# Two layers of stick-breaking attention, retention and memory attention with gates

A Trainium2 kernel in raw Bass, and a series of changes to it. Each change is traced through the code, then its result is given.

The kernel runs in phases: a prologue that builds the rotary table and the memory keys and values, then for each layer `project`, `mix` and `emit`, which pass their results through DRAM tensors. Inside a phase each engine has its own instruction stream, and hand-placed semaphores order the engines and the transfers. `mix` cuts the causal attention into units of one tile, one head and up to 512 keys, and each unit moves through stages 0 to `FOLD` while retention work and the value transposes are slotted between units by `SIDE`. Tile inputs alternate between two slots by `t % 2`, while `k_st` keeps the keys of the whole sequence. `Phase.__exit__` closes the block, clears the phase's semaphores and places an all-engine barrier.

## The inputs

The reference program's inputs, by name, type and shape:

~~~text
x: float32 [1, 2048, 1024]
mem: float32 [1, 256, 1024]
positions: int32 [1, 2048]
norm_g: float32 [2, 1024]
w_in: float32 [2, 1024, 3584]
w_out: float32 [2, 1024, 1024]
mem_norm_g: float32 [2, 1024]
w_mem_kv: float32 [2, 1024, 512]
mem_q_norm_g: float32 [2, 64]
mem_k_norm_g: float32 [2, 64]
ret_norm_g: float32 [2, 384]
~~~

## The kernel

This version passes the check below. Parts that the changes do not touch are left out, as marked.

~~~python
from contextlib import ExitStack
import numpy as np
import concourse.bass as bass
from concourse import mybir
F32 = mybir.dt.float32
F32R = mybir.dt.float32r
BF16 = mybir.dt.bfloat16
I32 = mybir.dt.int32
ALU = mybir.AluOpType
ACT = mybir.ActivationFunctionType
AX = mybir.AxisListType
P = 128
D_MODEL = 1024
SEQ = 2048
DEPTH = 2
HD = 64
SB_HEADS, RET_HEADS, MEM_HEADS = 6, 6, 4
MEM_TOKENS = 256
IN_WIDTH = (4 * SB_HEADS + 4 * RET_HEADS + 2 * MEM_HEADS) * HD
EPS = 1e-6
ROPE_BASE = 10000.0
KC = D_MODEL // P
TILES = SEQ // P
SPAN = 512
SPANS = SEQ // SPAN
NBLK = IN_WIDTH // P
SBP, RETP, MEMP = SB_HEADS // 2, RET_HEADS // 2, MEM_HEADS // 2
_SB, _RET, _MEM = 0, 4 * SBP, 4 * SBP + 4 * RETP
ORDER = list(range(_SB, _SB + 2 * SBP))
RETQ = len(ORDER)
ORDER += range(_RET, _RET + 2 * RETP)
SBV = len(ORDER)
ORDER += range(_SB + 2 * SBP, _SB + 3 * SBP)
RETV = len(ORDER)
ORDER += range(_RET + 2 * RETP, _RET + 3 * RETP)
MEMQ = len(ORDER)
# ... lines 37 to 40 left out
KINDS = (("split", 0, RETQ), ("rotate", RETQ, SBV), ("plain", SBV, GATE0), ("gate", GATE0, NBLK))
MIXP = SBP + RETP
ALLP = MIXP + MEMP
C_ID, C_MASK, C_AVG = 0, P, 2 * P
C_DEC = 3 * P
C_QD = C_DEC + RET_HEADS * P
C_KD = C_QD + RETP * P
C_CD = C_KD + RET_HEADS
C_FREQ = C_CD + RETP
C_SIGN = C_FREQ + 1
C_ALL = C_SIGN + 1
# ... lines 52 to 68 left out
def wide(ap, n):
    return ap.unsqueeze(2).broadcast_to([ap.shape[0], ap.shape[1], n])
def build(nc, x, mem, positions, norm_g, w_in, w_out, mem_norm_g, w_mem_kv, mem_q_norm_g, mem_k_norm_g,
          ret_norm_g, consts, out):
    proj = nc.dram_tensor("proj", (NBLK * P, SEQ), F32, kind="Internal").ap()
    proj_lo = nc.dram_tensor("proj_lo", (RETQ * P, SEQ), F32, kind="Internal").ap()
    mixed = nc.dram_tensor("mixed", (MIXP * P, SEQ), F32, kind="Internal").ap()
    rotary = nc.dram_tensor("rotary", (2 * P, SEQ), F32, kind="Internal").ap()
    mem_k = nc.dram_tensor("mem_k", (DEPTH, P, MEMP * MEM_TOKENS), F32, kind="Internal").ap()
    mem_v = nc.dram_tensor("mem_v", (DEPTH, P, 2 * MEM_HEADS * HD), F32, kind="Internal").ap()
    x_in = x.rearrange("b s d -> (b s) d")
    x_run = out.rearrange("b s d -> (b s) d")
    with ExitStack() as ctx:
        cst = ctx.enter_context(nc.sbuf_tensor("cst", [P, C_ALL], F32))
# ... lines 83 to 88 left out
class Phase:
# ... lines 90 to 95 left out
    def sb(self, name, shape, dt=F32):
        return self.stack.enter_context(self.nc.sbuf_tensor(f"{self.name}_{name}", shape, dt))
    def ps(self, name, shape):
        return self.stack.enter_context(self.nc.psum_tensor(f"{self.name}_{name}", shape, F32))
    def sem(self, name):
        s = self.stack.enter_context(self.nc.semaphore(f"{self.name}_{name}"))
        self.sems.append(s)
        return s
    def block(self):
        return self.inner.enter_context(self.nc.Block())
    def __exit__(self, *e):
        self.inner.__exit__(*e)
        if e[0] is None:
            for s in self.sems:
                self.nc.sync.sem_clear(s)
            self.nc.all_engine_barrier()
        self.stack.__exit__(*e)
def prologue(nc, cst, x_in, x_run, mem, positions, mem_norm_g, w_mem_kv, gq, gk, consts, rotary, mem_k, mem_v):
    MT = MEM_TOKENS // P
    KV = 2 * MEM_HEADS * HD
    KW = MEM_HEADS * HD
    NV = DEPTH * MT * MEM_HEADS
    with Phase(nc, "pro") as ph:
# ... lines 119 to 151 left out
        def _(sp):
            sp.dma_start(m_rows[:, :, :], mem[0].rearrange("(m p) d -> p m d", p=P)).then_inc(mem_in, 16)
            sp.dma_start(cst[:, :], consts).then_inc(cst_in, 16)
            for l in range(DEPTH):
                sp.dma_start(w_kv[:, l, :, :], w_mem_kv[l].rearrange("(c p) n -> p c n", p=P)).then_inc(w_loaded[l], 16)
                sp.dma_start(m_g[:, l, :], mem_norm_g[l].rearrange("(c p) -> p c", p=P),
                             allow_slow_non_contiguous=True).then_inc(g_in, 16)
            sp.dma_start(pos_i[:, :], positions.broadcast_to([P, SEQ])).then_inc(pos_in, 16)
            for l in range(DEPTH):
                for half in range(2):
                    for i, g in enumerate((gq, gk)):
                        sp.dma_start(qk_g[half * HD:(half + 1) * HD, i, l:l + 1],
                                     g[l].rearrange("(d o) -> d o", o=1)).then_inc(qk_in, 16)
            for i in range(2):
                sp.wait_ge(table_ready, i + 1)
                sp.dma_start(rotary[i * P:(i + 1) * P, :], table[:, i, :]).then_inc(table_stored, 16)
            sp.wait_ge(out_ready, 1)
            sp.dma_start(mem_v.rearrange("l p n -> p l n"), v_out[:, :, :, :].rearrange("p l m n -> p l (m n)")).then_inc(stored, 16)
            sp.wait_ge(out_ready, DEPTH + 1)
            sp.dma_start(mem_k.rearrange("l p n -> p l n"), k_out[:, :, :]).then_inc(stored, 16)
            sp.wait_ge(table_stored, 32)
            sp.wait_ge(stored, 32)
            sp.wait_ge(x_copied, 16 * 4)
        @block.gpsimd
        def _(pool):
            pool.wait_ge(mem_in, 16)
            for i in range(4):
                rows = slice(i * SEQ // 4, (i + 1) * SEQ // 4)
                pool.dma_start(x_run[rows, :], x_in[rows, :]).then_inc(x_copied, 16)
        @block.scalar
        def _(act_e):
            nc.scalar.preload_act_table_set("natural_log_exp_and_others")
            act_e.wait_ge(mem_in, 16)
            for m in range(MT):
                if m:
                    act_e.wait_ge(sq_ready, m)
                nc.scalar.activation(junk[:, :], m_rows[:, m, :], ACT.Square, accum_out=var[:, m:m + 1]).then_inc(sq_ready, 1)
            act_e.wait_ge(var_ready, 1)
            nc.scalar.activation(t[:, 0:MT], var[:, 0:MT], ACT.Ln).then_inc(act, 1)
            act_e.wait_ge(act, 1)
            nc.scalar.activation(y[:, 0:MT], t[:, 0:MT], ACT.Exp, scale=-0.5).then_inc(root_ready, 1)
            act_e.wait_ge(ang_ready, 1)
            nc.scalar.activation(table[:, 0, :], rest[:, :], ACT.Sin).then_inc(table_ready, 1)
            act_e.wait_ge(ang_ready, 2)
            nc.scalar.activation(table[:, 1, :], turns[:, :], ACT.Sin, scale=cst[:, C_SIGN:C_SIGN + 1]).then_inc(table_ready, 1)
            nc.scalar.preload_act_table_set("natural_log_exp_and_others")
            for k in range(DEPTH * MT):
                act_e.wait_ge(kv_ready, k + 1)
                nc.scalar.activation(ksq[:, k, :], ps_kv[:, k, 0:KW], ACT.Square).then_inc(sq_ready, 1)
            act_e.wait_ge(var_ready, 2)
            nc.scalar.activation(t[:, MT:MT + NV], var[:, MT:MT + NV], ACT.Ln).then_inc(act, 1)
            act_e.wait_ge(act, 2)
            nc.scalar.activation(y[:, MT:MT + NV], t[:, MT:MT + NV], ACT.Exp, scale=-0.5).then_inc(root_ready, 1)
        @block.tensor
        def _(pe):
            pe.wait_ge(cst_in, 16)
            pe.wait_ge(rows_ready, MT)
            for c in range(KC):
                for m in range(MT):
                    k = c * MT + m
                    mm = nc.tensor.transpose(ps_t[:, k // 4, (k % 4) * P:(k % 4 + 1) * P], m_rows[:, m, c * P:(c + 1) * P],
                                             cst[:, C_ID:C_ID + P])
            mm.then_inc(turned, 1)
            for l in range(DEPTH):
                pe.wait_ge(cols_ready, l + 2)
                pe.wait_ge(w_loaded[l], 16)
                for m in range(MT):
                    for c in range(KC):
                        mm = nc.tensor.matmul(ps_kv[:, l * MT + m, :], mg_cols[:, l, c, m * P:(m + 1) * P], w_kv[:, l, c, :],
                                              start=c == 0, stop=c == KC - 1)
                    mm.then_inc(kv_ready, 1)
            pe.wait_ge(kn_ready, 1)
            for l in range(DEPTH):
                for p in range(MEMP):
                    for m in range(MT):
                        mm = nc.tensor.transpose(ps_t[:, l, (p * MT + m) * P:(p * MT + m + 1) * P], kn[:, l * MT + m, p * P:(p + 1) * P],
                                                 cst[:, C_ID:C_ID + P])
                mm.then_inc(k_turned, 1)
# ... lines 230 to 295 left out
def project(nc, cst, layer, x_run, norm_g, w_in, rotary, proj, proj_lo):
    XR = 4
    PAIRS = NBLK // 2
    with Phase(nc, "prj") as ph:
# ... lines 300 to 349 left out
            def store(kind, n, c, at):
                if c == 0 and 2 <= n + 1 < NBLK:
                    load_w(n + 1)
                cols = slice(c * SPAN, (c + 1) * SPAN)
                if kind == "rotate":
                    sp.wait_ge(rotated, at - SPANS * RETQ + 1)
                else:
                    sp.wait_ge(evacuated, at + 1)
                sp.dma_start(proj[n * P:(n + 1) * P, cols], stage[:, c, :]).then_inc(stored[c], 16)
                if kind == "split":
                    sp.dma_start(proj_lo[n * P:(n + 1) * P, cols], extra[:, c, :]).then_inc(lo_stored[c], 16)
# ... lines 361 to 428 left out
        def _(pool):
            def w_split(pair, slot):
                n = 2 * pair + slot
                pool.wait_ge(whi_ready, n + 1)
                if isinstance(pair, int) and pair == 1 and slot == 0:
                    pool.wait_ge(acc_ready, 2 * SPANS - 1)
                elif not (isinstance(pair, int) and pair == 0):
                    pool.wait_ge(acc_ready, (n - 1) * SPANS)
                nc.gpsimd.tensor_tensor(w_lo[:, slot, :, :], w_raw[:, slot, :, :], w_hi[:, slot, :, :], ALU.subtract).then_inc(wlo_ready, 1)
            def blocks(pair, kind, last):
                for slot in range(2):
                    n = 2 * pair + slot
                    if not (last and slot == 1) and not (isinstance(pair, int) and pair + slot == 0):
                        w_split(pair + slot, 1 - slot)
                    if kind == "rotate":
                        for c in range(SPANS):
                            pool.wait_ge(evacuated, n * SPANS + c + 1)
                            nc.gpsimd.tensor_tensor(stage[:, c, :], stage[:, c, :], extra[:, c, :], ALU.add).then_inc(rotated, 1)
            for j in range(TILES):
                pool.wait_ge(hi_ready, j + 1)
                nc.gpsimd.tensor_tensor(h_lo[:, :, j * P:(j + 1) * P], hg[:, j % 2, :, :], h_hi[:, :, j * P:(j + 1) * P],
                                        ALU.subtract).then_inc(lo_ready, 1)
                if j in (0, 1):
                    w_split(0, j)
            by_pairs(pool, blocks)
        @block.vector
        def _(v):
# ... lines 456 to 489 left out
            for i in range(TILES + 2):
                if i < TILES:
                    v.wait_ge(squared, i + 1)
                    nc.vector.tensor_scalar(var[:, i:i + 1], var[:, i:i + 1], 1.0 / D_MODEL, EPS, ALU.mult, ALU.add).then_inc(var_ready, 1)
                if 0 <= i - 1 < TILES:
                    j = i - 1
                    v.wait_ge(root_ready, j + 1)
                    v.wait_ge(var_ready, j + 1)
                    s = slice(j, j + 1)
                    step(nc.vector.tensor_tensor(t[:, s], y[:, s], y[:, s], ALU.mult))
# ... lines 500 to 510 left out
        def _(pe):
            def turn(j):
                pe.wait_ge(x_scaled, j + 1)
                if j >= 2:
                    pe.wait_ge(hg_ready, j - 1)
                for k in range(KC):
                    mm = nc.tensor.transpose(ps_t[j % 2][:, k, :], x_t[:, j % XR, k * P:(k + 1) * P], cst[:, C_ID:C_ID + P])
                mm.then_inc(x_turned, 1)
            def matmuls(slot, c, a):
                for k in range(KC):
                    for i, (w, h) in enumerate(((w_hi, h_hi), (w_hi, h_lo), (w_lo, h_hi))):
                        mm = nc.tensor.matmul(a[:, :], w[:, slot, k, :], h[:, k, c * SPAN:(c + 1) * SPAN],
                                              start=k == 0 and i == 0, stop=k == KC - 1 and i == 2)
                mm.then_inc(acc_ready, 1)
            TURNS = ((6, 7), (8, 9), (10, 11), (12, 13, 14, 15), (), (), (), ())
            for j in range(6):
                turn(j)
            pe.wait_ge(whi_ready, 2)
            pe.wait_ge(wlo_ready, 2)
            for slot, c, at, bank in parts(0):
                if slot == 0:
                    pe.wait_ge(hi_ready, 4 * c + 4)
                    pe.wait_ge(lo_ready, 4 * c + 4)
                if at >= SPANS:
                    pe.wait_ge(evacuated, at - SPANS + 1)
                matmuls(slot, c, ps_a[bank])
                for j in TURNS[at]:
                    turn(j)
            with pe.Fori(1, PAIRS) as pair:
                for slot in range(2):
                    pe.wait_ge(whi_ready, 2 * pair + slot + 1)
                    pe.wait_ge(wlo_ready, 2 * pair + slot + 1)
                    for c in range(SPANS):
                        pe.wait_ge(evacuated, (2 * pair + slot - 1) * SPANS + c + 1)
                        matmuls(slot, c, ps_a[c])
# ... lines 546 to 549 left out
def units():
    found = []
    for t in range(TILES):
        count = -(-(t + 1) * P // SPAN)
        cuts = [(t + 1) * u // count * P for u in range(count + 1)]
        for h in range(SB_HEADS):
            for u in range(count - 1, -1, -1):
                found.append(Unit(len(found), t, h, cuts[u], cuts[u + 1] - cuts[u], u == count - 1, u == 0))
    return found
def mix(nc, cst, proj, proj_lo, mixed):
    U = units()
    first = [next(u.n for u in U if u.t == t) for t in range(TILES)] + [len(U)]
    SIDE = ("", "turn_v", "", "", "turn_k", "turn_rv", "", "", "", "scores1", "scores2", "", "", "", "out0", "", "out1", "",
            "out2", "", "kv", "", "", "")
    side = {}
    for t in range(TILES):
        n = first[t + 1] - first[t]
        for k, what in enumerate(SIDE):
            if what:
                side.setdefault(first[t] + k * n // len(SIDE), []).append((what, t + 1 if what == "turn_v" else t))
    B, W3 = 4, 3
    SIG, SCAN, WEIGH, TURN, SPLIT, PV, FOLD = range(1, 8)
    STEPS = len(U) + FOLD
    def at(n, stage):
        return (n - stage,) if 0 <= n - stage < len(U) else ()
    with Phase(nc, "mix") as ph:
# ... lines 576 to 608 left out
        s = {n: ph.sem(n) for n in names}
        (consts_ready, z_ready, sig_ready, scanned, seeded, weighted, w_turned, wt_hi, wt_lo, pv_ready, folded1, folded2,
         folded, zeroed, qdec_ready,
         v_turned, v_hi, v_lo, k_turned, rv_turned, khat_ready, rv_ready, scores1_ready, scores2_ready, sc_ready, out_ready,
         ret_copied, kv_ready,
         state_decayed, state_ready) = (s[n] for n in names)
        k_loaded = [ph.sem(f"k_loaded{i}") for i in range(2)]
        q_loaded = [ph.sem(f"q_loaded{i}") for i in range(2)]
        ret_loaded = [ph.sem(f"ret_loaded{i}") for i in range(2)]
        o_stored = [ph.sem(f"o_stored{i}") for i in range(2)]
        v_loaded = [ph.sem(f"v_loaded{i}") for i in range(2)]
        K_DMAS, Q_DMAS, RET_DMAS = 2, 4, 4
        block = ph.block()
        @block.sync
        def _(sp):
            his = proj[0:RETQ * P, :].rearrange("(h d) n -> d h n", d=HD)
            los = proj_lo.rearrange("(h d) n -> d h n", d=HD)
            values = proj[SBV * P:RETV * P, :].rearrange("(b p) n -> p b n", p=P)
            ret_qk = proj[RETQ * P:SBV * P, :].rearrange("(b p) n -> p b n", p=P)
            ret_q = proj[RETQ * P:(RETQ + RETP) * P, :].rearrange("(b i d) n -> i d b n", i=2, d=HD)
            ret_v = proj[RETV * P:MEMQ * P, :].rearrange("(b p) n -> p b n", p=P)
            to = mixed.rearrange("(b p) n -> p b n", p=P)
            def load_v(t):
                if t >= 2:
                    sp.wait_ge(v_turned, t - 1)
                sp.dma_start(v_in[:, t % 2, :, :], values[:, :, t * P:(t + 1) * P]).then_inc(v_loaded[t % 2], 16)
            def load_k(t):
                at, cols = t % 2, slice(t * P, (t + 1) * P)
                for half, of in enumerate((his, los)):
                    rows = slice(half * HD, (half + 1) * HD)
                    sp.dma_start(k_st[rows, :, cols].bitcast(F32), of[:, SB_HEADS:2 * SB_HEADS, cols]).then_inc(k_loaded[at], 16)
            def load_q(t):
                at, cols = t % 2, slice(t * P, (t + 1) * P)
                if t >= 2:
                    sp.wait_ge(z_ready, first[t - 1])
                for q, of in ((q_hi, his), (q_lo, los)):
                    for half in range(2):
                        rows = slice(half * HD, (half + 1) * HD)
                        sp.dma_start(q[rows, at, :, :].bitcast(F32), of[:, 0:SB_HEADS, cols]).then_inc(q_loaded[at], 16)
            def load_ret(t):
                at, cols = t % 2, slice(t * P, (t + 1) * P)
                if t >= 2:
                    sp.wait_ge(scores2_ready, t - 1)
                    sp.wait_ge(qdec_ready, t - 1)
                elif t == 0:
                    sp.wait_ge(zeroed, 1)
                for i in range(2):
                    rows, at_cols = slice(i * HD, (i + 1) * HD), slice(i * P, (i + 1) * P)
                    sp.dma_start(q_bd[rows, at, :, at_cols], ret_q[i, :, :, cols]).then_inc(ret_loaded[at], 16)
                sp.dma_start(r_in[:, at, 0:2 * RETP, :], ret_qk[:, :, cols]).then_inc(ret_loaded[at], 16)
                sp.dma_start(r_in[:, at, 2 * RETP:3 * RETP, :], ret_v[:, :, cols]).then_inc(ret_loaded[at], 16)
            def store(t):
                sp.wait_ge(folded, SBP * (t + 1))
                sp.wait_ge(ret_copied, t + 1)
                sp.dma_start(to[:, :, t * P:(t + 1) * P], o_t[:, t % 2, :, :]).then_inc(o_stored[t % 2], 16)
            for t in range(2):
                load_v(t)
                load_k(t)
                load_q(t)
                load_ret(t)
            for t in range(TILES + 1):
                if t + 2 < TILES:
                    load_v(t + 2)
                    load_ret(t + 2)
                    load_k(t + 2)
                if t:
                    store(t - 1)
                if t + 2 < TILES:
                    load_q(t + 2)
            for i in range(2):
                sp.wait_ge(o_stored[i], 16 * TILES // 2)
        @block.tensor
        def _(pe):
            def turn_v(t):
                if t >= TILES:
                    return
                pe.wait_ge(v_loaded[t % 2], 16 * (t // 2 + 1))
                if t == 1:
                    pe.wait_ge(v_lo, 1)
                if t >= 2:
                    pe.wait_ge(ret_copied, t - 1)
                for p in range(SBP):
                    mm = nc.tensor.transpose(ps_1[:, p * P:(p + 1) * P], v_in[:, t % 2, p, :], cst[:, C_ID:C_ID + P])
                mm.then_inc(v_turned, 1)
            def turn_k(t):
                pe.wait_ge(ret_loaded[t % 2], 16 * RET_DMAS * (t // 2 + 1))
                pe.wait_ge(v_lo, min(t + 2, TILES))
                pe.wait_ge(v_hi, min(t + 2, TILES))
# ... lines 697 to 700 left out
                mm.then_inc(k_turned, 1)
            def turn_rv(t):
                if t >= 1:
                    pe.wait_ge(state_ready, t)
                for p in range(RETP):
                    mm = nc.tensor.transpose(ps_2[:, p * P:(p + 1) * P], r_in[:, t % 2, 2 * RETP + p, :], cst[:, C_ID:C_ID + P])
                mm.then_inc(rv_turned, 1)
            def scores1(t):
                pe.wait_ge(khat_ready, t + 1)
                for p in range(2):
                    mm = nc.tensor.matmul(ps_1[:, p * 2 * P:(p + 1) * 2 * P], r_in[:, t % 2, RETP + p, :], q_bd[:, t % 2, p, :],
                                          start=True, stop=True)
                mm.then_inc(scores1_ready, 1)
            def scores2(t):
                pe.wait_ge(rv_ready, t + 1)
                nc.tensor.matmul(ps_2[:, 0:2 * P], r_in[:, t % 2, RETP + 2, :], q_bd[:, t % 2, 2, :],
# ... lines 717 to 740 left out
            for n in range(STEPS):
# ... lines 742 to 745 left out
                    for b in range(U[m].width // P):
                        mm = nc.tensor.transpose(ps_w[m % 2][:, b * P:(b + 1) * P], w_t[:, m % W3, b * P:(b + 1) * P], cst[:, C_ID:C_ID + P])
                    mm.then_inc(w_turned, 1)
                for m in at(n, 0):
                    u = U[m]
                    if m == first[u.t]:
                        pe.wait_ge(k_loaded[u.t % 2], 16 * K_DMAS * (u.t // 2 + 1))
                        pe.wait_ge(q_loaded[u.t % 2], 16 * Q_DMAS * (u.t // 2 + 1))
                    if m >= 2:
                        pe.wait_ge(sig_ready, m - 1)
                    z, keys = ps_z[m % 2][:, 0:u.width], k_st[:, u.h, u.lo:u.lo + u.width]
                    nc.tensor.matmul(z, q_hi[:, u.t % 2, u.h, :], keys, start=True, stop=False)
                    mm = nc.tensor.matmul(z, q_lo[:, u.t % 2, u.h, :], keys, start=False, stop=not u.first)
                    if u.first:
# ... lines 760 to 778 left out
        def _(act):
            def turn_v(t):
                if t >= TILES:
                    return
                act.wait_ge(v_turned, t + 1)
                nc.scalar.copy(v_st[:, t, :, 0, :], ps_1[:, 0:SBP * P].rearrange("p (h d) -> p h d", d=HD)).then_inc(v_hi, 1)
            def copy_rv(t):
# ... lines 786 to 822 left out
        def _(v):
            def turn_v(t):
                if t >= TILES:
                    return
                v.wait_ge(v_hi, t + 1)
                nc.vector.tensor_tensor(v_st[:, t, :, 1, :], ps_1[:, 0:SBP * P].rearrange("p (h d) -> p h d", d=HD),
                                        v_st[:, t, :, 0, :], ALU.subtract).then_inc(v_lo, 1)
            def decay_k(t):
                v.wait_ge(k_turned, t + 1)
# ... lines 832 to 862 left out
            for n in range(STEPS + 1):
# ... lines 864 to 889 left out
                for m in at(n, FOLD):
                    if U[m].last:
# ... lines 892 to 896 left out
                        rows = slice((u.h % 2) * HD, (u.h % 2 + 1) * HD)
                        nc.vector.tensor_tensor(f2[rows, pair % 2, :], ps_o[r % 2][0:HD, 0:2 * P], f1[:, r % 2, :], ALU.add).then_inc(folded2, 1)
        @block.gpsimd
        def _(pool):
            def decay_q(t):
                pool.wait_ge(ret_loaded[t % 2], 16 * RET_DMAS * (t // 2 + 1))
                if t:
                    pool.wait_ge(out_ready, t)
                nc.gpsimd.tensor_tensor(q_dec[:, :, :], r_in[:, t % 2, 0:RETP, :], cst[:, C_QD:C_KD].rearrange("p (b n) -> p b n", n=P),
                                        ALU.mult).then_inc(qdec_ready, 1)
            def decay_state(t):
                pool.wait_ge(out_ready, t + 1)
                if t:
                    pool.wait_ge(state_ready, t)
                nc.gpsimd.tensor_tensor(state[:, :, :], state[:, :, :], wide(cst[:, C_CD:C_CD + RETP], P), ALU.mult).then_inc(state_decayed, 1)
            jobs = {"turn_k": decay_q, "out2": decay_state}
            nc.gpsimd.memset(q_bd[:, :, :, :], 0.0).then_inc(zeroed, 1)
            pool.wait_ge(consts_ready, 4)
            for n in range(STEPS + 2):
                for m in at(n, WEIGH):
                    w = U[m].width
                    pool.wait_ge(scanned, m + 1)
                    pool.wait_ge(seeded, m + 1)
                    if m >= W3:
                        pool.wait_ge(w_turned, m - W3 + 1)
                    nc.gpsimd.tensor_tensor(w_t[:, m % W3, 0:w], beta[:, m % B, 0:w], stick[:, m % B, 1:w + 1], ALU.mult).then_inc(weighted, 1)
                for m in at(n, FOLD + 1):
                    u = U[m]
                    if u.last and u.h % 2:
                        pool.wait_ge(folded2, u.row + 1)
                        if u.t >= 2 and u.h == 1:
                            pool.wait_ge(o_stored[u.t % 2], 16 * (u.t // 2))
                        f = f2[:, u.row // 2 % 2, :]
                        nc.gpsimd.tensor_tensor(o_t[:, u.t % 2, u.h // 2, :], f[:, 0:P], f[:, P:2 * P], ALU.add).then_inc(folded, 1)
                for what, t in side.get(n - 1, ()):
                    if what in jobs:
                        jobs[what](t)
def emit(nc, cst, layer, proj, mixed, mem_k, mem_v, ret_norm_g, w_out, x_run):
    MT = MEM_TOKENS // P
    R, XR = 4, 3
    NR = RETP * P
    NVAR = NR + MEM_HEADS
    with Phase(nc, "emt") as ph:
# ... lines 940 to 959 left out
        m_hi = ph.sb("m_hi", [P, 2, ALLP, P], F32R)
        m_lo = ph.sb("m_lo", [P, 2, ALLP, P], F32R)
        ps_var = ph.ps("ps_var", [P, 512])
        ps_att = ph.ps("ps_att", [P, 512])
        ps_s = ph.ps("ps_s", [P, MEM_HEADS, MEM_TOKENS])
        ps_y = [ph.ps(f"ps_y{i}", [P, 512]) for i in range(4)]
        names = ("consts_in kb_ready kbhi_ready kblo_ready whi_ready wlo_ready squared summed var_ready log_ready root0 dve rooted "
                 "normed qhi_ready qlo_ready scored top_ready exped prob_ready p_turned pt_ready attended gated_mix gated split_hi "
                 "split_lo y_ready added gain_ready").split()
        s = {n: ph.sem(n) for n in names}
        (consts_in, kb_ready, kbhi_ready, kblo_ready, whi_ready, wlo_ready, squared, summed, var_ready, log_ready, root0, dve, rooted,
         normed, qhi_ready, qlo_ready, scored, top_ready, exped, prob_ready, p_turned, pt_ready, attended, gated_mix, gated, split_hi,
         split_lo, y_ready, added, gain_ready) = (s[n] for n in names)
        w_loaded = [ph.sem(f"w_loaded{c}") for c in range(ALLP)]
        loaded = [ph.sem(f"loaded{i}") for i in range(R)]
        x_loaded = [ph.sem(f"x_loaded{i}") for i in range(XR)]
        stored = [ph.sem(f"stored{i}") for i in range(XR)]
        DMAS = 3
        block = ph.block()
        STEPS = range(-2, TILES)
        W_STEPS = (range(ALLP // 2), range(ALLP // 2, ALLP))
        def here(t):
            return 0 <= t < TILES
        @block.sync
        def _(sp):
            w_l = w_out[bass.ds(layer, 1)].rearrange("o (c p) n -> (o p) c n", p=P)
            mix_v = mixed.rearrange("(b p) n -> p b n", p=P)
            mem_q = proj[MEMQ * P:GATE0 * P, :].rearrange("(b p) n -> p b n", p=P)
            gates = proj[GATE0 * P:NBLK * P, :].rearrange("(b p) n -> p b n", p=P)
            def load(t):
                at, cols = t % R, slice(t * P, (t + 1) * P)
                if t >= R:
                    sp.wait_ge(split_lo, t - R + 1)
                sp.dma_start(m[:, at, 0:MIXP, :], mix_v[:, :, cols]).then_inc(loaded[at], 16)
                sp.dma_start(m[:, at, MIXP:ALLP, :], mem_q[:, :, cols]).then_inc(loaded[at], 16)
                sp.dma_start(g[:, at, :, :], gates[:, :, cols]).then_inc(loaded[at], 16)
            def load_x(t):
                if t >= XR:
                    sp.wait_ge(stored[t % XR], 16 * (t // XR))
                sp.dma_start(x_t[:, t % XR, :], x_run[t * P:(t + 1) * P, :]).then_inc(x_loaded[t % XR], 16)
            load(0)
            sp.dma_start(k_raw[:, :, :], mem_k[bass.ds(layer, 1)].rearrange("o p (a n) -> (o p) a n", a=MEMP)).then_inc(consts_in, 16)
            sp.dma_start(m_v[:, :, :], mem_v[bass.ds(layer, 1)].rearrange("o p (a n) -> (o p) a n", a=MT)).then_inc(consts_in, 16)
            sp.dma_start(r_g[:, :], ret_norm_g[bass.ds(layer, 1)].rearrange("o (c p) -> (o p) c", p=P),
                         allow_slow_non_contiguous=True).then_inc(consts_in, 16)
            for t in range(1, R):
                if t <= len(W_STEPS):
                    for c in W_STEPS[t - 1]:
                        sp.dma_start(wo_raw[:, c, :], w_l[:, c, :]).then_inc(w_loaded[c], 16)
                load(t)
            load_x(0)
            for t in range(TILES + 1):
                if here(t + R):
                    load(t + R)
                if here(t + 1):
                    load_x(t + 1)
                if t:
                    sp.wait_ge(added, 2 * t)
                    sp.dma_start(x_run[(t - 1) * P:t * P, :], x_t[:, (t - 1) % XR, :]).then_inc(stored[(t - 1) % XR], 16)
            for i in range(XR):
                sp.wait_ge(stored[i], 16 * len(range(i, TILES, XR)))
        @block.scalar
        def _(act):
            def square(t):
                act.wait_ge(loaded[t % R], 16 * DMAS * (t // R + 1))
                if t:
                    act.wait_ge(summed, t)
                nc.scalar.activation(sq[:, :, :], m[:, t % R, SBP:ALLP, :], ACT.Square).then_inc(squared, 1)
            def q_split(t):
                if t >= 2:
                    act.wait_ge(scored, t - 1)
                nc.scalar.copy(q_hi[:, t % 2, :, :], m[:, t % R, MIXP:ALLP, :]).then_inc(qhi_ready, 1)
            def roots(t):
                act.wait_ge(var_ready, t + 1)
                nc.scalar.activation(tmp[:, :], var[:, :], ACT.Ln).then_inc(log_ready, 1)
                act.wait_ge(log_ready, t + 1)
                nc.scalar.activation(root[:, t % 2, :], tmp[:, :], ACT.Exp, scale=-0.5).then_inc(root0, 1)
            def exps(t):
                act.wait_ge(top_ready, t + 1)
# ... lines 1039 to 1048 left out
            def split(t):
                act.wait_ge(gated, t + 1)
                if t >= 2:
                    act.wait_ge(y_ready, 2 * (t - 1))
                nc.scalar.copy(m_hi[:, t % 2, :, :], m[:, t % R, :, :]).then_inc(split_hi, 1)
            nc.scalar.preload_act_table_set("natural_log_exp_and_others")
            square(0)
            q_split(0)
            act.wait_ge(kb_ready, 3)
            nc.scalar.copy(kb_hi[:, :, :], kb_raw[:, :, :, :].rearrange("p a b n -> p a (b n)")).then_inc(kbhi_ready, 1)
            for t in STEPS:
                if here(t + 1):
# ... lines 1061 to 1066 left out
                if t < 0:
                    for c in W_STEPS[t + 2]:
                        act.wait_ge(w_loaded[c], 16)
                        nc.scalar.copy(wo_hi[:, c, :], wo_raw[:, c, :]).then_inc(whi_ready, 1)
                if here(t + 1):
                    turned(t + 1)
                    split(t + 1)
        @block.vector
        def _(v):
            n_dve = [0]
            def step(ins):
                n_dve[0] += 1
                ins.then_inc(dve, 1)
                v.wait_ge(dve, n_dve[0])
            def variance(t):
                v.wait_ge(summed, t + 1)
                if t:
                    v.wait_ge(rooted, t)
                nc.vector.tensor_scalar(var[:, :], ps_var[:, 0:NVAR], EPS, None, ALU.add).then_inc(var_ready, 1)
            def norm(t):
                v.wait_ge(root0, t + 1)
                v.wait_ge(var_ready, t + 1)
                r = root[:, t % 2, :]
                step(nc.vector.tensor_tensor(tmp[:, :], r, r, ALU.mult))
                step(nc.vector.scalar_tensor_tensor(tmp[:, :], tmp[:, :], -0.5, var[:, :], ALU.mult, ALU.mult))
                nc.vector.scalar_tensor_tensor(r, tmp[:, :], 1.5, r, ALU.add, ALU.mult).then_inc(rooted, 1)
                v.wait_ge(rooted, t + 1)
                nc.vector.tensor_tensor(m[:, t % R, SBP:MIXP, :], m[:, t % R, SBP:MIXP, :],
                                        r[:, 0:NR].rearrange("p (b n) -> p b n", n=P), ALU.mult).then_inc(normed, 1)
# ... lines 1096 to 1105 left out
            def gate_mix(t):
                v.wait_ge(gain_ready, t + 1)
                v.wait_ge(normed, t + 1)
                nc.vector.tensor_tensor(m[:, t % R, 0:MIXP, :], m[:, t % R, 0:MIXP, :], g[:, t % R, 0:MIXP, :], ALU.mult).then_inc(gated_mix, 1)
            def gate_mem(t):
                v.wait_ge(attended, t + 1)
                v.wait_ge(qlo_ready, t + 1)
                v.wait_ge(squared, t + 1)
                nc.vector.tensor_tensor(m[:, t % R, MIXP:ALLP, :], ps_att[:, 0:MEMP * P].rearrange("p (b n) -> p b n", n=P),
                                        g[:, t % R, MIXP:ALLP, :], ALU.mult).then_inc(gated, 1)
            def add(t, half):
                v.wait_ge(y_ready, 2 * t + half + 1)
                if half == 0:
                    v.wait_ge(x_loaded[t % XR], 16 * (t // XR + 1))
                cols = slice(half * 512, (half + 1) * 512)
                nc.vector.tensor_tensor(x_t[:, t % XR, cols], ps_y[2 * (t % 2) + half][:, :], x_t[:, t % XR, cols], ALU.add).then_inc(added, 1)
            nc.vector.memset(kb_raw[:, :, :, :], 0.0).then_inc(kb_ready, 1)
            v.wait_ge(kb_ready, 1)
            v.wait_ge(consts_in, 48)
            for i in range(2):
                rows = slice(i * HD, (i + 1) * HD)
                nc.vector.tensor_copy(kb_raw[rows, :, i, :], k_raw[rows, :, :]).then_inc(kb_ready, 1)
            v.wait_ge(kbhi_ready, 1)
            nc.vector.tensor_tensor(kb_lo[:, :, :], kb_raw[:, :, :, :].rearrange("p a b n -> p a (b n)"), kb_hi[:, :, :],
                                    ALU.subtract).then_inc(kblo_ready, 1)
            for t in STEPS:
                if here(t + 1):
                    tops(t + 1)
                if here(t + 2):
                    variance(t + 2)
                if here(t - 1):
                    add(t - 1, 1)
                if here(t + 1):
                    gate_mix(t + 1)
                    probs(t + 1)
                if here(t + 2):
                    norm(t + 2)
                if t < 0:
                    for c in W_STEPS[t + 2]:
                        v.wait_ge(whi_ready, c + 1)
                        nc.vector.tensor_tensor(wo_lo[:, c, :], wo_raw[:, c, :], wo_hi[:, c, :], ALU.subtract).then_inc(wlo_ready, 1)
                if here(t):
                    add(t, 0)
                if here(t + 1):
                    gate_mem(t + 1)
            add(TILES - 1, 1)
        @block.gpsimd
        def _(pool):
            def gains(t):
                pool.wait_ge(loaded[t % R], 16 * DMAS * (t // R + 1))
                nc.gpsimd.tensor_tensor(g[:, t % R, SBP:MIXP, :], g[:, t % R, SBP:MIXP, :], wide(r_g[:, :], P), ALU.mult).then_inc(gain_ready, 1)
            def q_split(t):
                pool.wait_ge(qhi_ready, t + 1)
                if t >= 2:
                    pool.wait_ge(scored, t - 1)
                nc.gpsimd.tensor_tensor(q_lo[:, t % 2, :, :], m[:, t % R, MIXP:ALLP, :], q_hi[:, t % 2, :, :], ALU.subtract).then_inc(qlo_ready, 1)
            def split(t):
                pool.wait_ge(split_hi, t + 1)
                if t >= 2:
                    pool.wait_ge(y_ready, 2 * (t - 1))
                nc.gpsimd.tensor_tensor(m_lo[:, t % 2, :, :], m[:, t % R, :, :], m_hi[:, t % 2, :, :], ALU.subtract).then_inc(split_lo, 1)
            pool.wait_ge(consts_in, 48)
            gains(0)
            q_split(0)
            for t in STEPS:
                if here(t + 3):
                    gains(t + 3)
                    q_split(t + 3)
                if here(t + 1):
                    split(t + 1)
        @block.tensor
        def _(pe):
            def sums(t):
                pe.wait_ge(squared, t + 1)
                if t:
                    pe.wait_ge(var_ready, t)
                nc.tensor.matmul(ps_var[:, 0:NR], cst[:, C_AVG:C_AVG + P], sq[:, 0:RETP, :].rearrange("p b n -> p (b n)"), start=True, stop=True)
                for p in range(MEMP):
                    mm = nc.tensor.matmul(ps_var[:, NR + 2 * p:NR + 2 * p + 2], sq[:, RETP + p, :], cst[:, C_AVG:C_AVG + P:HD],
                                          start=True, stop=True)
                mm.then_inc(summed, 1)
            def scores(t):
                pe.wait_ge(qhi_ready, t + 1)
                pe.wait_ge(qlo_ready, t + 1)
                if t:
                    pe.wait_ge(pt_ready, t)
                for p in range(MEMP):
                    to = ps_s[:, 2 * p:2 * p + 2, :].rearrange("p h n -> p (h n)")
                    nc.tensor.matmul(to, q_hi[:, t % 2, p, :], kb_hi[:, p, :], start=True, stop=False)
                    nc.tensor.matmul(to, q_hi[:, t % 2, p, :], kb_lo[:, p, :], start=False, stop=False)
                    mm = nc.tensor.matmul(to, q_lo[:, t % 2, p, :], kb_hi[:, p, :], start=False, stop=True)
                mm.then_inc(scored, 1)
            def turn(t):
                pe.wait_ge(prob_ready, t + 1)
                for h in range(MEM_HEADS):
                    for b in range(MT):
                        mm = nc.tensor.transpose(ps_s[:, h, b * P:(b + 1) * P], prob[:, h, b * P:(b + 1) * P], cst[:, C_ID:C_ID + P])
                mm.then_inc(p_turned, 1)
            def attend(t):
                pe.wait_ge(pt_ready, t + 1)
                if t:
                    pe.wait_ge(gated, t)
                for h in range(MEM_HEADS):
                    rows = slice((h % 2) * HD, (h % 2 + 1) * HD)
                    for b in range(MT):
                        mm = nc.tensor.matmul(ps_att[rows, (h // 2) * P:(h // 2 + 1) * P], m_v[:, b, h * HD:(h + 1) * HD],
                                              prob_t[:, h, b, :], start=b == 0, stop=b == MT - 1)
                mm.then_inc(attended, 1)
            def project_part(t, part):
# ... lines 1215 to 1217 left out
                    pe.wait_ge(split_lo, t + 1)
                if quarter == 0 and t >= 2:
                    pe.wait_ge(added, 2 * (t - 2) + half + 1)
                cols = slice(half * 512, (half + 1) * 512)
                for c in range(quarter * ALLP // 2, (quarter + 1) * ALLP // 2):
                    if t == 0 and part < 2:
                        pe.wait_ge(wlo_ready, c + 1)
                    for i, (a, w) in enumerate(((m_hi, wo_hi), (m_hi, wo_lo), (m_lo, wo_hi))):
                        mm = nc.tensor.matmul(ps_y[2 * (t % 2) + half][:, :], a[:, t % 2, c, :], w[:, c, cols],
                                              start=c == 0 and i == 0, stop=c == ALLP - 1 and i == 2)
                if quarter == 1:
                    mm.then_inc(y_ready, 1)
            pe.wait_ge(consts_in, 48)
            pe.wait_ge(kbhi_ready, 1)
            pe.wait_ge(kblo_ready, 1)
            for t in STEPS:
                if here(t + 1):
                    scores(t + 1)
                if here(t + 2):
                    sums(t + 2)
                if here(t):
# ... lines 1239 to 1248 left out
_INS = ["x", "mem", "positions", "norm_g", "w_in", "w_out", "mem_norm_g", "w_mem_kv", "mem_q_norm_g", "mem_k_norm_g", "ret_norm_g"]
def kernel(**inputs):
# ... lines 1251 to 1257 left out
    for name, a in arrays.items():
        args.append(nc.dram_tensor(name, a.shape, mybir.dt.from_np(a.dtype), kind="ExternalInput").ap())
    out = nc.dram_tensor("out_x", (1, SEQ, D_MODEL), F32, kind="ExternalOutput").ap()
# ... lines 1261 to 1264 left out
~~~

## The check

Each version is built for the chip and then run in the instruction-level simulator with its race detector on. The run must end, and the outputs must be finite and agree with the reference within bounds. A version can fail by a data race (a PSUM bank conflict among them), a semaphore race, a deadlock, NaN or inf, wrong values, a read of memory that it has not written, or a refusal by the build. The simulator fills memory that was never written with NaN and refuses most reads of bytes that still belong to an earlier tile.

## Change 1, to the kernel above

~~~diff
--- before.py
+++ after.py
@@ -612,12 +612,11 @@
          v_turned, v_hi, v_lo, k_turned, rv_turned, khat_ready, rv_ready, scores1_ready, scores2_ready, sc_ready, out_ready,
          ret_copied, kv_ready,
          state_decayed, state_ready) = (s[n] for n in names)
-        k_loaded = [ph.sem(f"k_loaded{i}") for i in range(2)]
-        q_loaded = [ph.sem(f"q_loaded{i}") for i in range(2)]
+        sb_loaded = [ph.sem(f"sb_loaded{i}") for i in range(2)]
         ret_loaded = [ph.sem(f"ret_loaded{i}") for i in range(2)]
         o_stored = [ph.sem(f"o_stored{i}") for i in range(2)]
         v_loaded = [ph.sem(f"v_loaded{i}") for i in range(2)]
-        K_DMAS, Q_DMAS, RET_DMAS = 2, 4, 4
+        SB_DMAS, RET_DMAS = 6, 4
         block = ph.block()
         @block.sync
         def _(sp):
@@ -636,7 +635,7 @@
                 at, cols = t % 2, slice(t * P, (t + 1) * P)
                 for half, of in enumerate((his, los)):
                     rows = slice(half * HD, (half + 1) * HD)
-                    sp.dma_start(k_st[rows, :, cols].bitcast(F32), of[:, SB_HEADS:2 * SB_HEADS, cols]).then_inc(k_loaded[at], 16)
+                    sp.dma_start(k_st[rows, :, cols].bitcast(F32), of[:, SB_HEADS:2 * SB_HEADS, cols]).then_inc(sb_loaded[at], 16)
             def load_q(t):
                 at, cols = t % 2, slice(t * P, (t + 1) * P)
                 if t >= 2:
@@ -644,7 +643,7 @@
                 for q, of in ((q_hi, his), (q_lo, los)):
                     for half in range(2):
                         rows = slice(half * HD, (half + 1) * HD)
-                        sp.dma_start(q[rows, at, :, :].bitcast(F32), of[:, 0:SB_HEADS, cols]).then_inc(q_loaded[at], 16)
+                        sp.dma_start(q[rows, at, :, :].bitcast(F32), of[:, 0:SB_HEADS, cols]).then_inc(sb_loaded[at], 16)
             def load_ret(t):
                 at, cols = t % 2, slice(t * P, (t + 1) * P)
                 if t >= 2:
@@ -669,8 +668,8 @@
             for t in range(TILES + 1):
                 if t + 2 < TILES:
                     load_v(t + 2)
+                    load_k(t + 2)
                     load_ret(t + 2)
-                    load_k(t + 2)
                 if t:
                     store(t - 1)
                 if t + 2 < TILES:
@@ -749,8 +748,7 @@
                 for m in at(n, 0):
                     u = U[m]
                     if m == first[u.t]:
-                        pe.wait_ge(k_loaded[u.t % 2], 16 * K_DMAS * (u.t // 2 + 1))
-                        pe.wait_ge(q_loaded[u.t % 2], 16 * Q_DMAS * (u.t // 2 + 1))
+                        pe.wait_ge(sb_loaded[u.t % 2], 16 * SB_DMAS * (u.t // 2 + 1))
                     if m >= 2:
                         pe.wait_ge(sig_ready, m - 1)
                     z, keys = ps_z[m % 2][:, 0:u.width], k_st[:, u.h, u.lo:u.lo + u.width]
~~~

The change merges k_loaded and q_loaded into one pair of semaphores, sb_loaded, on which the tensor engine waits once per tile, and issues load_k(t + 2) ahead of load_ret(t + 2). Two things are to be checked: whether 16 * SB_DMAS * (t // 2 + 1) counts exactly the transfers up to tile t of its parity, and whether load_k(t + 2) is issued only after tile t's sb_loaded wait has passed.

`load_k` issues 2 transfers and `load_q` 4, each adding 16 to `sb_loaded[t % 2]`, so one tile adds 96 and `SB_DMAS` is 6. The wait asks for 96 at tiles 0 and 1 and 192 at tiles 2 and 3. That total is exact up to tile t of its parity.

After the fill, the SP queue runs `load_v(2)`, `load_k(2)`, `load_ret(2)`. The one wait between the fill and these keys is `sp.wait_ge(v_turned, t - 1)`, that is `v_turned` >= 1. `turn_v(0)`, which `side` does not hold and which comes ahead of the unit loop, raises it after `v_loaded[0]`, and `load_v(0)` is issued ahead of `load_k(0)`, so it says nothing about tile 0's keys, its queries or the tensor engine's wait at unit 0. The waits on `scores2_ready` and `qdec_ready` stand in `load_ret(2)`, behind the keys.

Keys of tile 2 therefore add to `sb_loaded[0]` while tile 0's six transfers can be in flight. The Trainium skill's DMA page says transfers sharing a semaphore can fill each other's count. The wait for 96 may pass on five transfers of tile 0 and one of tile 2, and the scores then read bytes that have not landed.

Verdict: it fails with a semaphore race.

Result: the version failed with a semaphore race.

~~~text
SemaphoreRace: SP (I-2658) increments semaphore 187:mix_sb_loaded0 from 96 to 112 and is not ordered after PE (I-2924)'s wait for it >= 96, which can be met by SP (I-2634) (incremented it to 16), SP (I-2635) (incremented it to 32), SP (I-2636) (incremented it to 48), SP (I-2637) (incremented it to 64), SP (I-2638) (incremented it to 80), SP (I-2639) (incremented it to 96) and also by SP (I-2635) (incremented it to 32), SP (I-2636) (incremented it to 48), SP (I-2637) (incremented it to 64), SP (I-2638) (incremented it to 80), SP (I-2639) (incremented it to 96) and this update: on hardware the wait may pass after either.
~~~

## Change 2, to the kernel above

~~~diff
--- before.py
+++ after.py
@@ -612,12 +612,11 @@
          v_turned, v_hi, v_lo, k_turned, rv_turned, khat_ready, rv_ready, scores1_ready, scores2_ready, sc_ready, out_ready,
          ret_copied, kv_ready,
          state_decayed, state_ready) = (s[n] for n in names)
-        k_loaded = [ph.sem(f"k_loaded{i}") for i in range(2)]
-        q_loaded = [ph.sem(f"q_loaded{i}") for i in range(2)]
+        sb_loaded = [ph.sem(f"sb_loaded{i}") for i in range(2)]
         ret_loaded = [ph.sem(f"ret_loaded{i}") for i in range(2)]
         o_stored = [ph.sem(f"o_stored{i}") for i in range(2)]
         v_loaded = [ph.sem(f"v_loaded{i}") for i in range(2)]
-        K_DMAS, Q_DMAS, RET_DMAS = 2, 4, 4
+        SB_DMAS, RET_DMAS = 6, 4
         block = ph.block()
         @block.sync
         def _(sp):
@@ -636,7 +635,7 @@
                 at, cols = t % 2, slice(t * P, (t + 1) * P)
                 for half, of in enumerate((his, los)):
                     rows = slice(half * HD, (half + 1) * HD)
-                    sp.dma_start(k_st[rows, :, cols].bitcast(F32), of[:, SB_HEADS:2 * SB_HEADS, cols]).then_inc(k_loaded[at], 16)
+                    sp.dma_start(k_st[rows, :, cols].bitcast(F32), of[:, SB_HEADS:2 * SB_HEADS, cols]).then_inc(sb_loaded[at], 16)
             def load_q(t):
                 at, cols = t % 2, slice(t * P, (t + 1) * P)
                 if t >= 2:
@@ -644,7 +643,7 @@
                 for q, of in ((q_hi, his), (q_lo, los)):
                     for half in range(2):
                         rows = slice(half * HD, (half + 1) * HD)
-                        sp.dma_start(q[rows, at, :, :].bitcast(F32), of[:, 0:SB_HEADS, cols]).then_inc(q_loaded[at], 16)
+                        sp.dma_start(q[rows, at, :, :].bitcast(F32), of[:, 0:SB_HEADS, cols]).then_inc(sb_loaded[at], 16)
             def load_ret(t):
                 at, cols = t % 2, slice(t * P, (t + 1) * P)
                 if t >= 2:
@@ -749,8 +748,7 @@
                 for m in at(n, 0):
                     u = U[m]
                     if m == first[u.t]:
-                        pe.wait_ge(k_loaded[u.t % 2], 16 * K_DMAS * (u.t // 2 + 1))
-                        pe.wait_ge(q_loaded[u.t % 2], 16 * Q_DMAS * (u.t // 2 + 1))
+                        pe.wait_ge(sb_loaded[u.t % 2], 16 * SB_DMAS * (u.t // 2 + 1))
                     if m >= 2:
                         pe.wait_ge(sig_ready, m - 1)
                     z, keys = ps_z[m % 2][:, 0:u.width], k_st[:, u.h, u.lo:u.lo + u.width]
~~~

The change replaces k_loaded and q_loaded by one pair of semaphores, sb_loaded, with a single tensor-engine wait per tile, and keeps the order of the loads. Two things are to be checked: whether the waits in load_ret(t + 2) hold load_k(t + 2) back until tile t's sb_loaded wait has passed, and whether SB_DMAS equals the transfers that load_k and load_q count per tile.

`load_k(t + 2)` stands behind `load_ret(t + 2)` on the SP queue and has no wait of its own. `load_ret(t + 2)` waits for `scores2_ready` >= t + 1, which belongs to `scores2(t)`. `SIDE` holds `scores2` at index 10 of 24, so its key is `first[t] + 10 * n // 24`: 2 units past `first[t]` in a tile of 6 units, 10 in a tile of 24. The tensor engine takes tile t's `sb_loaded` wait at unit `first[t]`, earlier in its stream. Thus no key transfer of tile t + 2 can count before that wait has passed. `load_q(t + 2)` comes later again, behind `z_ready` >= `first[t + 1]`.

`load_k` counts 2 transfers and `load_q` 4, which is `SB_DMAS` = 6. Tiles 0 and 1 of the fill use different semaphores. At tile t's wait the semaphore can hold at most 96 * (t // 2 + 1), and it holds that only when every transfer has delivered its full 16.

The two replaced waits stood side by side, so the single wait needs the same transfers. The SP order is unchanged, and no new circle of waits arises.

Verdict: it passes the check.

Result: the version passed the check.

## Change 3, to the kernel above

~~~diff
--- before.py
+++ after.py
@@ -106,8 +106,9 @@
     def __exit__(self, *e):
         self.inner.__exit__(*e)
         if e[0] is None:
-            for s in self.sems:
-                self.nc.sync.sem_clear(s)
+            engines = (self.nc.sync, self.nc.scalar, self.nc.vector, self.nc.tensor, self.nc.gpsimd)
+            for i, s in enumerate(self.sems):
+                engines[i % len(engines)].sem_clear(s)
             self.nc.all_engine_barrier()
         self.stack.__exit__(*e)
 def prologue(nc, cst, x_in, x_run, mem, positions, mem_norm_g, w_mem_kv, gq, gk, consts, rotary, mem_k, mem_v):
@@ -963,13 +964,14 @@
         ps_att = ph.ps("ps_att", [P, 512])
         ps_s = ph.ps("ps_s", [P, MEM_HEADS, MEM_TOKENS])
         ps_y = [ph.ps(f"ps_y{i}", [P, 512]) for i in range(4)]
-        names = ("consts_in kb_ready kbhi_ready kblo_ready whi_ready wlo_ready squared summed var_ready log_ready root0 dve rooted "
+        names = ("consts_in k_in kb_ready kbhi_ready kblo_ready whi_ready squared summed var_ready log_ready root0 dve rooted "
                  "normed qhi_ready qlo_ready scored top_ready exped prob_ready p_turned pt_ready attended gated_mix gated split_hi "
                  "split_lo y_ready added gain_ready").split()
         s = {n: ph.sem(n) for n in names}
-        (consts_in, kb_ready, kbhi_ready, kblo_ready, whi_ready, wlo_ready, squared, summed, var_ready, log_ready, root0, dve, rooted,
+        (consts_in, k_in, kb_ready, kbhi_ready, kblo_ready, whi_ready, squared, summed, var_ready, log_ready, root0, dve, rooted,
          normed, qhi_ready, qlo_ready, scored, top_ready, exped, prob_ready, p_turned, pt_ready, attended, gated_mix, gated, split_hi,
          split_lo, y_ready, added, gain_ready) = (s[n] for n in names)
+        wlo_even, wlo_odd = ph.sem("wlo_even"), ph.sem("wlo_odd")
         w_loaded = [ph.sem(f"w_loaded{c}") for c in range(ALLP)]
         loaded = [ph.sem(f"loaded{i}") for i in range(R)]
         x_loaded = [ph.sem(f"x_loaded{i}") for i in range(XR)]
@@ -1138,12 +1140,16 @@
                 if here(t + 1):
                     gate_mix(t + 1)
                     probs(t + 1)
+                if t == STEPS[0]:
+                    v.wait_ge(kbhi_ready, 1)
+                    nc.vector.tensor_tensor(kb_lo[:, :, :], kb_raw[:, :, :, :].rearrange("p a b n -> p a (b n)"), kb_hi[:, :, :],
+                                            ALU.subtract).then_inc(kblo_ready, 1)
                 if here(t + 2):
                     norm(t + 2)
                 if t < 0:
-                    for c in W_STEPS[t + 2]:
+                    for c in W_STEPS[t + 2][0::2]:
                         v.wait_ge(whi_ready, c + 1)
-                        nc.vector.tensor_tensor(wo_lo[:, c, :], wo_raw[:, c, :], wo_hi[:, c, :], ALU.subtract).then_inc(wlo_ready, 1)
+                        nc.vector.tensor_tensor(wo_lo[:, c, :], wo_raw[:, c, :], wo_hi[:, c, :], ALU.subtract).then_inc(wlo_even, 1)
                 if here(t):
                     add(t, 0)
                 if here(t + 1):
@@ -1164,13 +1170,17 @@
                 if t >= 2:
                     pool.wait_ge(y_ready, 2 * (t - 1))
                 nc.gpsimd.tensor_tensor(m_lo[:, t % 2, :, :], m[:, t % R, :, :], m_hi[:, t % 2, :, :], ALU.subtract).then_inc(split_lo, 1)
-            pool.wait_ge(consts_in, 48)
+            pool.wait_ge(consts_in, 32)
             gains(0)
             q_split(0)
             for t in STEPS:
                 if here(t + 3):
                     gains(t + 3)
                     q_split(t + 3)
+                if t < 0:
+                    for c in W_STEPS[t + 2][1::2]:
+                        pool.wait_ge(whi_ready, c + 1)
+                        nc.gpsimd.tensor_tensor(wo_lo[:, c, :], wo_raw[:, c, :], wo_hi[:, c, :], ALU.subtract).then_inc(wlo_odd, 1)
                 if here(t + 1):
                     split(t + 1)
         @block.tensor
@@ -1185,6 +1195,9 @@
                                           start=True, stop=True)
                 mm.then_inc(summed, 1)
             def scores(t):
+                if t == 0:
+                    pe.wait_ge(kbhi_ready, 1)
+                    pe.wait_ge(kblo_ready, 1)
                 pe.wait_ge(qhi_ready, t + 1)
                 pe.wait_ge(qlo_ready, t + 1)
                 if t:
@@ -1202,6 +1215,8 @@
                         mm = nc.tensor.transpose(ps_s[:, h, b * P:(b + 1) * P], prob[:, h, b * P:(b + 1) * P], cst[:, C_ID:C_ID + P])
                 mm.then_inc(p_turned, 1)
             def attend(t):
+                if t == 0:
+                    pe.wait_ge(consts_in, 32)
                 pe.wait_ge(pt_ready, t + 1)
                 if t:
                     pe.wait_ge(gated, t)
@@ -1221,15 +1236,12 @@
                 cols = slice(half * 512, (half + 1) * 512)
                 for c in range(quarter * ALLP // 2, (quarter + 1) * ALLP // 2):
                     if t == 0 and part < 2:
-                        pe.wait_ge(wlo_ready, c + 1)
+                        pe.wait_ge((wlo_even, wlo_odd)[c % 2], c // 2 + 1)
                     for i, (a, w) in enumerate(((m_hi, wo_hi), (m_hi, wo_lo), (m_lo, wo_hi))):
                         mm = nc.tensor.matmul(ps_y[2 * (t % 2) + half][:, :], a[:, t % 2, c, :], w[:, c, cols],
                                               start=c == 0 and i == 0, stop=c == ALLP - 1 and i == 2)
                 if quarter == 1:
                     mm.then_inc(y_ready, 1)
-            pe.wait_ge(consts_in, 48)
-            pe.wait_ge(kbhi_ready, 1)
-            pe.wait_ge(kblo_ready, 1)
             for t in STEPS:
                 if here(t + 1):
                     scores(t + 1)
~~~

The change spreads sem_clear over five engines, shares the wo_lo subtractions between vector and gpsimd, adds a kb_lo subtraction inside the vector loop, and moves or lowers waits on consts_in, kbhi_ready and kblo_ready. Two things are to be checked: whether consts_in at 32 means that r_g has landed for gains and m_v for attend, and whether kb_lo stays unwritten once scores has passed its kblo_ready wait.

SP issues `k_raw`, `m_v` and `r_g` one after another, each adding 16 to `consts_in`, 48 in all; no line moves `k_raw` onto the new `k_in`. The pool now runs `pool.wait_ge(consts_in, 32)` and then `gains(0)`, which reads `r_g`. With three transfers in flight, 32 can come from `k_raw` and `m_v`, or from `m_v` and `r_g`. The Trainium skill's DMA page says that transfers complete independently, so a partial total does not tell which bytes have landed. The pool can pass while `r_g` is still under way, and multiply the gates by bytes not yet written. `attend` is covered otherwise: `pt_ready` follows `scores(0)`, whose `kblo_ready` wait follows `v.wait_ge(consts_in, 48)`.

The vector engine keeps its `kb_lo` subtraction ahead of the loop and repeats it at `t == STEPS[0]`. The first raises `kblo_ready` to 1, which is all `scores` asks for, so the second write is not ordered against the matmuls of `scores(0)` reading `kb_lo`. That is a second fault. `scores(0)` also needs `qlo_ready`, which the pool raises after its `consts_in` wait, so the pool's wait is met first.

Verdict: it fails with a semaphore race.

Result: the version failed with a semaphore race.

~~~text
SemaphoreRace: Pool (I-13838) waits for semaphore $197 emt_consts_in >= 32, which can be met by SP (I-12739) (incremented it to 16), SP (I-12740) (incremented it to 32) and also by SP (I-12740) (incremented it to 32), SP (I-12745) (incremented it to 48): on hardware the wait may pass after either.
~~~
